# A change to a kernel

A Trainium2 kernel in raw Bass. Each change is traced through the code before it is run; then its result is given, and at the end why.

## The inputs

From the reference program:

~~~python
D_MODEL = 1024
BATCH = 1
SEQ = 1024
DEPTH = 1
DEC_BATCH = 1
DEC_SEQ = 32
PAST_LEN = 128
CHUNK = 64
D_MIX = D_MODEL
W_A = D_MIX // 2
W_B = D_MIX - W_A
LRU_BLOCKS = 8
LRU_BW = W_A // LRU_BLOCKS
CONV_W = 4
LRU_C = 8.0
H_B = 4
DK = W_B // H_B
DV = W_B // H_B
N_ADA = 6
PEER_HEADS = 8
N_KEYS = 128
N_EXPERTS = N_KEYS * N_KEYS
D_QUERY = 256
PEER_TOPK = 16
PEER_BLOCK = 128
EPS = 1e-6
OFF_XA = 0
OFF_GA = OFF_XA + W_A
OFF_Q = OFF_GA + W_A
OFF_K = OFF_Q + W_B
OFF_V = OFF_K + W_B
OFF_O = OFF_V + W_B
OFF_I = OFF_O + W_B
OFF_F = OFF_I + H_B
N_IN = OFF_F + H_B
kernel_name = 'hybrid_rglru_mlstm_peer_stream'
~~~

The reference program's inputs, by name, type and shape:

~~~text
x_prompt: float32 [1, 1024, 1024]
x_sample: float32 [1, 32, 1024]
c_prompt: float32 [1, 1024]
c_sample: float32 [1, 1024]
state_lru_h: float32 [1, 1, 512]
state_lru_conv: float32 [1, 1, 3, 512]
state_mlstm_C: float32 [1, 1, 4, 128, 128]
state_mlstm_n: float32 [1, 1, 4, 128]
state_mlstm_m: float32 [1, 1, 4]
norm1_w: float32 [1, 1024]
ada_w: float32 [1, 1024, 6144]
ada_b: float32 [1, 6144]
w_in: float32 [1, 1024, 3080]
b_in: float32 [1, 3080]
conv_w: float32 [1, 4, 512]
conv_b: float32 [1, 512]
lru_wr: float32 [1, 8, 64, 64]
lru_br: float32 [1, 512]
lru_wi: float32 [1, 8, 64, 64]
lru_bi: float32 [1, 512]
lru_lambda: float32 [1, 512]
mlstm_norm_w: float32 [1, 512]
w_out: float32 [1, 1024, 1024]
norm2_w: float32 [1, 1024]
peer_wq: float32 [1, 1024, 2048]
peer_k1: float32 [1, 128, 128]
peer_k2: float32 [1, 128, 128]
peer_u: float32 [1, 16384, 1024]
peer_v: float32 [1, 16384, 1024]
final_norm_w: float32 [1024]
~~~

## The kernel

This version passes the check below. Parts that the changes do not touch are left out, as marked.

~~~python
from contextlib import ExitStack
import concourse.bass as bass
from concourse import mybir
F32 = mybir.dt.float32
BF16 = mybir.dt.bfloat16
I32 = mybir.dt.int32
U32 = mybir.dt.uint32
ALU = mybir.AluOpType
ACT = mybir.ActivationFunctionType
AXX = mybir.AxisListType.X
P = 128
D = 1024
KD = D // P
SEQ, DEC = 1024, 32
T = SEQ + DEC
NT = SEQ // P + 1
# ... lines 17 to 19 left out
PAD = CONV_W - 1
LRU_C = 8.0
H_B = 4
DK = P
N_IN = 2 * W_A + 4 * W_B + 2 * H_B
HEADS, TOPK = 8, 16
GROUPS = P // DEC
S_STEPS = HEADS // GROUPS
# ... lines 28 to 34 stand in the diff
N_PRM = 162
ZG = [(0, 384), (384, 384), (768, 288)]
QT = T // 4
# ... lines 38 to 48 left out
ROUTE_AT = {1: -7, 2: 5, 3: 11, 4: 22, 5: 36, 6: 50, 7: 64, 8: 78, 9: 92, 10: 106, 11: 120,
            12: 133, 13: 146, 14: 159, 15: 172}
ROUTE_AT.update({m: 184 + 16 * (m - 16) for m in range(16, (NT - 1) * HEADS + S_STEPS)})
# ... lines 52 to 58 stand in the diff
        (1, 1, H_B), (1, 1, W_A), (1, 1, PAD, W_A), (1, 1, H_B, DK, DK), (1, 1, H_B, DK), (1, 1, H_B)]
def rows(t):
    return P if t < NT - 1 else DEC
ORDER = [NT - 1] + list(range(NT - 1))
def stream(t):
    return 0 if t < NT - 1 else 1
def build(nc, A, outs):
    with ExitStack() as ctx:
# ... lines 67 to 71 left out
        top_dram = nc.dram_tensor("top_dram", (H_B, T), F32, kind="Internal").ap()
        x1_dram = nc.dram_tensor("x1_dram", (T, D), F32, kind="Internal").ap()
        r_hT = sb("r_hT", [P, KD * T])
        r_qk = sb("r_qk", [P, NT * D])
        r_vo = sb("r_vo", [P, NT * (4 * 129 + 512)])
        r_yT = sb("r_yT", [P, KD * T])
        r_w = sb("r_w", [P, 12288])
# ... lines 79 to 84 left out
        kwj = sb("kwj", [P, P])
# ... lines 86 to 93 left out
        hT = r_hT[:, :].rearrange("p (k t) -> p k t", k=KD)
        xin = r_vo[:, 0:NT * D].rearrange("p (t d) -> p t d", t=NT)
        ada = [a.rearrange("p (k n) -> p k n", k=KD) for a in (
            r_qk[:, 0:4096], r_qk[:, 4096:8192], r_w[:, 4096:8192])]
        ada_half = [r_w[:, 8192 + i * 2048:10240 + i * 2048].rearrange("p (k n) -> p k n", k=4) for i in range(2)]
        abias = r_yT[0:2, 2048:4096].rearrange("p (b n) -> p b n", b=4)
        modrow = r_yT[0:2, 0:2048].rearrange("p (b n) -> p b n", b=4)
        acc = [r_yT[:, 7424 + s * 512:7936 + s * 512] for s in range(2)]
        late_bias, late_row = ([r_wq[:, a + i * 256:a + (i + 1) * 256] for i in range(2)] for a in (0, 512))
        sq_junk = r_yT[:, 5120:6144]
        wblk = r_w[:, 0:8192].rearrange("p (s k n) -> p s k n", s=8, k=KD)
        qk = r_qk[:, :].rearrange("p (t a h n) -> p t a h n", t=NT, a=2, h=H_B)
        y_rows = r_yT[:, 0:SEQ * FT].rearrange("p (t f n) -> p f t n", t=NT - 1, f=FT)
        y_last = r_yT[:, SEQ * FT:T * FT].rearrange("p (f n) -> p f n", f=FT)
        lru = [r_vo[:, i * XL:(i + 1) * XL] for i in range(8)] + [r_yT[:, 4 * T + i * XL:4 * T + (i + 1) * XL] for i in range(3)]
        xpad, ga, uu = lru[0:2], lru[2:4], lru[4:6]
        rr, ii, aa, dd, pp = lru[6], lru[7], lru[8], lru[9], lru[10]
        wv = r_w[:, 4096:8192].rearrange("p (k n) -> p k n", k=KD)
        wo = r_w[:, 8192:12288].rearrange("p (k n) -> p k n", k=KD)
        vext = r_vo[:, 0:NT * 516].rearrange("p (t h e) -> p t h e", t=NT, h=H_B)
        og = r_vo[:, NT * 516:NT * 1028].rearrange("p (t n) -> p t n", t=NT)
        ra = [r_yT[0:8, (4 + i) * T:(5 + i) * T] for i in range(4)]
# ... lines 116 to 122 stand in the diff
        xr = [hT[:, i:i + 2, 512:SEQ] for i in (4, 6)]
        a2b = r_wr[:, :]
        cst = r_wq[:, :].rearrange("p (b h e) -> p b h e", b=4, h=H_B)
        wout = r_w[:, 0:8192].rearrange("p (c k n) -> p c k n", c=2, k=KD)
# ... lines 127 to 134 stand in the diff
        def work(n):
            bat[0] += n
# ... lines 137 to 160 left out
        h2Ts = r_yT[:, SEQ * FT:SEQ * FT + KD * DEC].rearrange("p (k c) -> p k c", k=KD)
        qs = [r_wr[:, 3 * QC:3 * QC + HEADS * DEC], r_qs[:, :]]
        at = [0]
        def col(n):
            at[0] += n
            return prm[:, at[0] - n:at[0]]
# ... lines 167 to 176 left out
        assert at[0] == N_PRM
# ... lines 178 to 206 left out
        ps = ctx.enter_context(nc.psum_tensor("ps", [P, 8, 512], F32))
# ... lines 208 to 220 left out
        z_mm, z_ev, lg_mm, lg_ev = (sem(n) for n in ("z_mm", "z_ev", "lg_mm", "lg_ev"))
# ... lines 222 to 227 left out
        k_tr, kw_ready, s_mm, d_exp, p_ready, c_mm, c_upd, n_mm, i_mm, n_ev, nd_done, h_ready, h_sq = (
            sem(n) for n in ("k_tr", "kw_ready", "s_mm", "d_exp", "p_ready", "c_mm", "c_upd",
                             "n_mm", "i_mm", "n_ev", "nd_done", "h_ready", "h_sq"))
        h_rt, y_ready, y_tr, y_ev = sem("h_rt"), sem("y_ready"), sem("y_tr"), sem("y_ev")
# ... lines 232 to 260 left out
            def link(self, ins):
                self.mark(ins)
                self.need()
# ... lines 264 to 267 left out
        def h2h(t, c):
            if t < NT - 1 and c == 0:
                return r_yT[:, t * 512:(t + 1) * 512]
            return r_vo[:, NT * 516 - 548:NT * 516 - 36] if c == 0 else og[:, t, :]
        def y_tile(t, k):
            if k >= FT:
                return og[:, t, (k - FT) * P:(k - FT) * P + rows(t)]
# ... lines 275 to 281 left out
            p = number(t, h) % HEADS
            return t - 1 if t and p == HEADS - 2 else HEADS - 1 if (t, p) == (NT - 2, HEADS - 1) else None
# ... lines 284 to 292 stand in the diff
        for n in range(N_SLOTS):
            free += [(n - PLACES, RING + i) for i in range(PLACES - RING) if n == JOIN]
# ... lines 295 to 311 left out
        spans = {}
        for n, x in enumerate(slots):
            spans.setdefault((x[0], x[2] // 2), []).append(n)
# ... lines 315 to 327 left out
        lb = ["xa0", "ga0", "xa1", "G0", "ga1", "xa2", "q0", "G1", "ga2", "xa3", "q1", "G2", "ga3", "q2", "q3", "G3",
              "k0", "k1", "k2", "k3"]
# ... lines 330 to 339 stand in the diff
        def blk(b):
            return b[:-1], int(b[-1]), (zcol[b[:-1]] + int(b[-1]))
# ... lines 342 to 344 left out
        def _(sp):
            sp.dma_start(prm[:, 0:N_PRM], A["params"]).then_inc(ld_prm, 16)
            bias_rows = A["ada_b"][0].rearrange("(b n) -> b n", b=12)
            for t in range(NT):
                sp.dma_start(xin[0:rows(t), t, :], x_rows[t]).then_inc(ld_x[t // 3], 16)
            def load_block(b):
                sp.dma_start(ada[b], A["ada_w"][b].rearrange("p (k n) -> p k n", k=KD)).then_inc(ada_ld[b], 16)
            def load_halves(b):
                w = A["ada_w"][b].rearrange("p (k n) -> p k n", k=KD)
                for i in range(2):
                    if b == 4:
                        sp.wait_ge(ada_mm, 4)
                    elif b >= 5:
                        sp.wait_ge(half_done[i], b - 4)
                    sp.dma_start(ada_half[i], w[:, 4 * i:4 * i + 4, :]).then_inc(half_ld[i], 16)
            def load_z(i):
                if i >= 8:
                    sp.wait_ge(z_mm, 3 * (i - 7))
                elif i >= 4:
# ... lines 364 to 366 left out
            def halves_to(dst, src, done):
                for q in range(2):
                    sp.dma_start(dst[64 * q:64 * q + 64], src[256 * q:256 * q + 256].partition_broadcast(64)).then_inc(done, 16)
# ... lines 370 to 408 left out
            sp.wait_ge(z_mm, VO + V_UNITS)
# ... lines 410 to 413 left out
            def load_x(t):
# ... lines 415 to 418 left out
                sp.dma_start(xr[t % 2][0:rows(t)], x_rows[t].rearrange("t (c n) -> t c n", c=2)).then_inc(xr_ld[t % 2], 16)
            def store_x1(t):
                sp.wait_ge(x1_ready, t + 1)
                sp.dma_start(x1_dram[t * P:t * P + rows(t), :].rearrange("t (c n) -> t c n", c=2),
                             xr[t % 2][0:rows(t)]).then_inc(x1_st[t % 2], 16)
            sp.wait_ge(z_mm, VO + 2 * NT)
# ... lines 425 to 430 left out
            sp.wait_ge(c_upd, NT)
# ... lines 432 to 483 left out
        def _(pool):
# ... lines 485 to 500 left out
            pool.wait_ge(z_ev, ZIF)
# ... lines 502 to 506 left out
            pool.dma_start(cst[:, 2, :, 0:DK], A["state_mlstm_C"][0, 0].rearrange("h k v -> k h v")).then_inc(st_ld, 16)
            pool.dma_start(cst[:, 2, :, DK:DK + 1], A["state_mlstm_n"][0, 0].rearrange("h (k j) -> k h j", j=1),
                           allow_slow_non_contiguous=True).then_inc(st_ld, 16)
            def store(dst, src):
                n_out[0] += 16
                pool.dma_start(dst, src, allow_slow_non_contiguous=True).then_inc(out_st, 16)
# ... lines 513 to 517 left out
            def mod_rows(dst, c, s, n, done):
                src = mod_dram[s, c * D:(c + 1) * D].partition_broadcast(n)
                pool.dma_start(dst[0:n], src if dst is a2b else src.rearrange("p (c n) -> p c n", c=2)).then_inc(done, 16)
            def store_state(s, b):
                store(outs[4 + 5 * s][0, 0].rearrange("h k v -> k h v"), cst[:, b, :, 0:DK])
                store(outs[5 + 5 * s][0, 0].rearrange("h (k j) -> k h j", j=1), cst[:, b, :, DK:DK + 1])
# ... lines 524 to 532 left out
            def cut_future(i):
                r = rows(ORDER[i])
                pool.wait_ge(d_exp, i + 1)
                nc.gpsimd.affine_select(out=decay[0:r, :, 0:r], in_=decay[0:r, :, 0:r], compare_op=ALU.is_ge, fill=0.0, base=0,
# ... lines 537 to 539 left out
            pool.wait_ge(c_upd, 1)
# ... lines 541 to 543 left out
            pool.wait_ge(z_ev, VO + 2 * NT)
            for dst, c in ((g1p, 2), (a2b, 4), (sh2b, 3)):
                mod_rows(dst, c, 0, P, bcp_ld)
# ... lines 547 to 549 left out
            for n, (t, h, g, c, b, m) in enumerate(slots):
                i = place[n]
                if n == 0 or m != slots[n - 1][5]:
# ... lines 553 to 562 stand in the diff
                                        bass.IndirectOffsetOnAxis(gidx_t[:, t % 2, h, c:c + 1], 0)).then_inc(e_ld[i], 16)
            pool.wait_ge(out_st, n_out[0])
        @block.tensor
        def _(pe):
# ... lines 567 to 587 left out
            def turn_x(t):
                r = rows(t)
# ... lines 590 to 615 left out
            def z_bank():
                u = unit[0]
                unit[0] += 1
                if u >= 4:
                    pe.wait_ge(z_ev, u - 3)
# ... lines 621 to 670 left out
            def value_gate(j):
# ... lines 672 to 674 left out
                prior = [p for p in range(j) if vo_bank[p] == bank]
                if j == 6:
                    pe.wait_ge(mod_ev, 12)
                if prior:
                    pe.wait_ge(z_ev, VO + (3 if prior[-1] == 1 else prior[-1] + 1))
                elif bank == 7:
                    pe.wait_ge(mod_ev, 12)
                elif bank == 6:
                    pe.wait_ge(lg_ev, 24)
                else:
                    pe.wait_ge(z_ev, 48 if bank == 3 else VO)
                if j == 0:
                    pe.wait_ge(vo_ld[1], 16)
                if i == 0:
                    pe.wait_ge(vo_ld[0], 32)
                    for k in range(KD):
                        for q in range(4):
                            m = nc.tensor.matmul(ps[32 * q:32 * q + 32, bank, 0:256], hT[:, k, SEQ:T],
# ... lines 693 to 706 left out
            def turn_keys(i):
                t = ORDER[i]
                r = rows(t)
# ... lines 710 to 714 left out
            def products(i):
                t = ORDER[i]
                r = rows(t)
                pe.wait_ge(kw_ready, i + 1)
# ... lines 719 to 730 stand in the diff
                t = ORDER[i]
                r = rows(t)
                if i >= 1:
                    pe.wait_ge(n_ev, i)
                    pe.wait_ge(nd_done, i)
                else:
                    pe.wait_ge(z_ev, VO + 14)
                pe.wait_ge(p_ready, i + 1)
                for h in range(H_B):
# ... lines 740 to 748 stand in the diff
                    m = nc.tensor.matmul(dst, qk[:, t, 0, h, 0:r], cst[:, src, h, :], start=True, stop=True)
                m.then_inc(i_mm, 1)
            def turn_y(i):
                t = ORDER[i]
                r = rows(t)
                pe.wait_ge(y_ready, i + 1)
                if i >= 1:
                    pe.wait_ge(y_ev, i)
                for j in range(4):
                    m = nc.tensor.transpose(ps[:, 1, j * P:j * P + r], og[0:r, t, j * P:(j + 1) * P], ident[0:r, 0:r])
                m.then_inc(y_tr, 1)
            def project(t, c, ks=range(KD)):
                r = rows(t)
                if t == 0 and ks[0] == 0:
                    pe.wait_ge(wout_ld[c], 16)
# ... lines 764 to 770 stand in the diff
                        for j in range(4):
                            m = nc.tensor.matmul(ps[32 * j:32 * j + 32, bank, 0:256], y_tile(t, k),
                                                 wout[:, j // 2, k, 256 * (j % 2):256 * (j % 2) + 256],
                                                 start=k == 0, stop=k == KD - 1)
                    m.then_inc(o_mm, 2)
                    return
                for k in ks:
                    m = nc.tensor.matmul(ps[0:r, bank, :], y_tile(t, k), wout[:, c, k, :], start=k == 0, stop=k == KD - 1)
                if k == KD - 1:
# ... lines 780 to 786 stand in the diff
                if t >= 2:
                    pe.wait_ge(f_var, t - 1)
                for k in range(4):
                    m = nc.tensor.transpose(ps[:, turn_bank(t, j), k * P:k * P + r],
                                            h2h(t, j)[0:r, k * P:(k + 1) * P], ident[0:r, 0:r])
                m.then_inc(h2_tr, 1)
# ... lines 793 to 799 left out
            def query(t, h, p):
# ... lines 801 to 822 left out
            def scores(t, h):
# ... lines 824 to 829 stand in the diff
                for c in range(2):
                    mm = nc.tensor.matmul(ps[:, query_bank(m), 384:385], qsq[:, c, :], ones[:, 0:1], start=c == 0, stop=c == 1)
                mm.then_inc(r_mm, 1)
            def turn_places(m):
                pe.wait_ge(idx_x, m + 1)
                if m:
                    pe.wait_ge(gate_ready, m)
                for k in range(4):
                    mm = nc.tensor.matmul(ps[k * DEC:(k + 1) * DEC, 6, 16:32], sel32, xi[:, :, k:NG:4],
                                          start=True, stop=True)
                mm.then_inc(idx_t, 1)
            def turn_gates(m):
                pe.wait_ge(gate_x, m + 1)
                pe.wait_ge(idx_ready, m + 1)
                for k in range(4):
                    mm = nc.tensor.matmul(ps[k * DEC:(k + 1) * DEC, 6, 32:48], sel32, xg[:, :, k:NG:4],
                                          start=True, stop=True)
                mm.then_inc(gate_t2, 1)
# ... lines 848 to 853 left out
            def mix(s):
                t, h, q, _, _, _ = slots[s]
# ... lines 856 to 861 stand in the diff
                    mm = nc.tensor.matmul(ps[c * DEC:(c + 1) * DEC, q // 2, (q % 2) * QC:(q % 2 + 1) * QC], diag[:, s % 4, :],
# ... lines 863 to 871 left out
            pe.wait_ge(ld_nw, 32)
# ... lines 873 to 916 stand in the diff
                    if s - ROUTE_AT[m] == 0 and m < number(NT - 1, 0):
                        query(*tile_head(m), tile_head(m)[0] % 2)
# ... lines 919 to 922 left out
                mix(s)
# ... lines 924 to 931 stand in the diff
                    if s - ROUTE_AT[m] == 4:
                        scores(*tile_head(m))
                    if s - ROUTE_AT[m] == piece(m):
# ... lines 935 to 940 stand in the diff
                    sum_squares(t - 1, 4)
            sum_squares(NT - 1, 1)
        @block.scalar
        def _(act):
# ... lines 945 to 951 left out
            def squares(g):
                act.wait_ge(ld_x[g], 48)
                for t in range(3 * g, 3 * g + 3):
                    r = rows(t)
                    if t:
                        act.wait_ge(x_sq, t)
                    nc.scalar.activation(sq_junk[0:r], xin[0:r, t, :], ACT.Square, accum_out=ssq[0:r, t:t + 1]).then_inc(x_sq, 1)
# ... lines 959 to 962 left out
            def evict_x(t):
                r = rows(t)
# ... lines 965 to 981 left out
            for k in (2, 5):
                for s, c in ((0, slice(0, SEQ)), (1, slice(SEQ, T))):
# ... lines 984 to 988 left out
            def evac_z(b):
                nonlocal unit
                kind, j, cb = blk(b)
                if kind == "xa":
                    dst, off = xpad[j % 2], PAD
                    if j >= 2:
                        act.wait_ge(conv_done, j - 1)
                elif kind == "ga":
                    dst, off = ga[j % 2], 0
                    if j >= 2:
                        act.wait_ge(lru_y, 2 * (j - 1))
                else:
                    dst = qk[:, :, 0 if kind == "q" else 1, j, :]
                scale, bias = (DK ** -0.5, binq[:, j:j + 1]) if kind == "q" else (1.0, binT[:, cb:cb + 1])
                for c0, n in ZG:
# ... lines 1004 to 1014 left out
                    m.then_inc(z_ev, 1)
                    unit += 1
            def gates(f):
                if f:
                    act.wait_ge(lru_scan, f)
                for w, (dst, bias) in enumerate(((rr, hbr), (ii, hbi))):
                    for g in range(3):
                        v = f * 6 + w * 3 + g
                        act.wait_ge(lg_mm, v + 1)
                        nc.scalar.activation(dst[:, g * LG:(g + 1) * LG], ps[:, 4 + v % 3, 0:LG], ACT.Tanh, scale=0.5,
                                             bias=bias[:, f:f + 1]).then_inc(lg_ev, 1)
# ... lines 1026 to 1040 left out
            for b in lb:
# ... lines 1042 to 1045 left out
                if b == "k1":
# ... lines 1047 to 1051 left out
                    m.then_inc(z_ev, 3)
# ... lines 1053 to 1056 left out
            def open_gate(i):
                t = ORDER[i]
                r = rows(t)
                act.wait_ge(z_ev, evicted(i, 1))
                nc.scalar.activation(og[0:r, t, :], og[0:r, t, :], ACT.Tanh, scale=0.5).then_inc(og_t, 1)
# ... lines 1062 to 1068 left out
            def decay_exp(i):
                t = ORDER[i]
                r = rows(t)
# ... lines 1072 to 1076 left out
                for h in range(H_B):
                    m = nc.scalar.activation(decay[0:r, h, 0:r], top_b[0:r, h, t * P:t * P + r], ACT.Exp, scale=-1.0,
                                             bias=colT[0:r, t, 3, h:h + 1])
                m.then_inc(d_exp, 1)
            def numerators(i):
                r = rows(ORDER[i])
                act.wait_ge(i_mm, i + 1)
                if i >= 2:
                    act.wait_ge(h_ready, i - 1)
                nc.scalar.activation(nd[i % 2][0:r, 0:3, :], ps[0:r, 2, 0:387].rearrange("p (h e) -> p h e", h=3), ACT.Copy)
                nc.scalar.activation(nd[i % 2][0:r, 3, :], ps[0:r, 3, 0:129], ACT.Copy).then_inc(n_ev, 1)
            def head_norms(i):
                r = rows(ORDER[i])
                act.wait_ge(h_ready, i + 1)
# ... lines 1091 to 1097 stand in the diff
                act.wait_ge(h_sq, 4 * i + 4)
                nc.scalar.activation(ssqh[0:r, 4 * i:4 * i + 4], ssqh[0:r, 4 * i:4 * i + 4], ACT.Sqrt, scale=1.0 / DK,
                                     bias=epsc[0:r]).then_inc(h_rt, 1)
            def turned_y(i):
                t = ORDER[i]
                r = rows(t)
                act.wait_ge(y_tr, i + 1)
                nc.scalar.activation(og[:, t, :].rearrange("p (j t) -> p j t", j=4)[:, :, 0:r],
                                     ps[:, 1, :].rearrange("p (j t) -> p j t", j=4)[:, :, 0:r], ACT.Copy).then_inc(y_ev, 1)
            def x1_norm(t):
                r = rows(t)
                act.wait_ge(x1_ready, t + 1)
                nc.scalar.activation(junk[0:r], xr[t % 2][0:r], ACT.Square, accum_out=ssq2[0:r, t:t + 1]).then_inc(x1_sq, 1)
            def x1_root(t):
                r = rows(t)
                act.wait_ge(x1_sq, t + 1)
                nc.scalar.activation(ssq2[0:r, t:t + 1], ssq2[0:r, t:t + 1], ACT.Sqrt, scale=1.0 / D,
                                     bias=epsc[0:r]).then_inc(x1_rt, 1)
            def turned(t, j, p, r):
                act.wait_ge(h2_tr, t * 2 + (j + 1))
                nc.scalar.activation(h2T[p][:, 4 * j:4 * j + 4, 0:r],
                                     ps[:, turn_bank(t, j), :].rearrange("p (k t) -> p k t", k=4)[:, :, 0:r],
                                     ACT.Copy).then_inc(h2_ev, 1)
# ... lines 1121 to 1124 left out
            def query(t, h):
                m = number(t, h)
                act.wait_ge(q_mm, m + 1)
                act.wait_ge(r_mm, m + 1)
                q, sh = ps[:, query_bank(m), 0:256].rearrange("p (c t) -> p c t", c=2), sample_head(t, h)
                nc.scalar.activation(qts[:, :, :], q, ACT.Copy)
                if sh is not None:
                    for c in range(2):
                        nc.scalar.activation(qs[c].rearrange("p (h t) -> p h t", h=HEADS)[:, sh, :],
                                             ps[:, 4, 256 + c * DEC:256 + (c + 1) * DEC], ACT.Copy)
                nc.scalar.activation(qsq[:, :, :], q, ACT.Square).then_inc(q_sb, 1)
            def query_sample(h):
                act.wait_ge(r_mm, number(NT - 1, h) + 1)
                for c in range(2):
                    last = nc.scalar.activation(qsq[:, c, :], qs[c][:, h * P:(h + 1) * P], ACT.Square)
                last.then_inc(q_sb, 1)
            def norm(m):
                act.wait_ge(r_mm, m + 2)
                act.wait_ge(r_cp, m + 1)
                nc.scalar.activation(qrt, ps[:, query_bank(m), 384:385], ACT.Sqrt, scale=1.0 / DQ, bias=epsc).then_inc(q_rt, 1)
            def softmax(m):
                act.wait_ge(p_in, m + 1)
                nc.scalar.activation(pexp, sv, ACT.Exp, scale=qrs, bias=nsv0, accum_out=psm).then_inc(p_exp, 1)
            wch = Chain(act, w_step)
            def weight(s):
# ... lines 1150 to 1155 left out
                wch.mark(nc.scalar.activation(sq[:, i:i + 1], d, ACT.Square, scale=GELU_C ** 0.5 / TANH_K))
# ... lines 1157 to 1169 left out
            def copy_rows(b, c):
                act.wait_ge(x_rep, 2 * b + c + 1)
                if b >= 2 and c == 0:
                    act.wait_ge(dot_done, first[b - 1])
                if b == 1 and c == 0:
                    act.wait_ge(state_st, 32)
                    act.wait_ge(out_st, 16 * (N_STATE_STORES - 2))
                nc.scalar.activation(xrep[b % 2][:, c * 512:(c + 1) * 512], ps[:, 2, :], ACT.Copy).then_inc(x_copy, 1)
# ... lines 1178 to 1180 left out
                nc.scalar.activation(frs[:, 0:nq], frs[:, 0:nq], ACT.Sqrt).then_inc(f_rt, 1)
            act.sem_inc(q_sb, 1)
# ... lines 1183 to 1199 stand in the diff
                    open_gate(5)
                    open_gate(6)
# ... lines 1202 to 1226 stand in the diff
                t, j = slots[s][0], s - slots[s][0] * TILE_SLOTS
                weight(s)
                for c in range(2):
# ... lines 1230 to 1235 stand in the diff
                        x1_root(u)
                    if u == NT - 1 and s == at + 16:
                        turned_sample()
                for m in routes(s):
                    if s == ROUTE_AT[m] + 2 and m < number(NT - 1, 0):
                        query(*tile_head(m))
                    elif s == ROUTE_AT[m] + 2:
                        query_sample(m - number(NT - 1, 0))
                    if s - ROUTE_AT[m] == 6 and m > 1:
                        norm(m)
                    if s - ROUTE_AT[m] == (13 if m in FAST else 17):
                        softmax(m)
# ... lines 1248 to 1251 left out
                if t < NT - 2 and j in (TURN_AT[0] + 3, TURN_AT[1] + 3):
                    turned(t + 1, int(j > TURN_AT[0] + 3), (t + 1) % 2, P)
            final_root(NT - 1)
        @block.vector
        def _(dve):
# ... lines 1257 to 1261 left out
            link(V.tensor_scalar(ce, ce, 1.0, None, ALU.add))
# ... lines 1263 to 1267 left out
            link(V.tensor_reduce(sel32, ident[:, :].rearrange("p (c j) -> p j c", j=DEC), AXX, ALU.add))
            V.tensor_copy(spread[:, :].rearrange("p (c j) -> p c j", c=4), sel32.unsqueeze(1).broadcast_to([P, 4, DEC]))
            link(V.tensor_reduce(jm, ident[:, :].rearrange("p (g j) -> p g j", j=DEC), AXX, ALU.add))
            def log1p(y, w, p):
                link(V.tensor_scalar(w, y, 2.0, None, ALU.add))
# ... lines 1273 to 1276 left out
                for c in reversed(LOG1P[:-1]):
                    link(V.scalar_tensor_tensor(p, p, c, w, ALU.add, ALU.mult))
                link(V.scalar_tensor_tensor(p, p, 1.0, y, ALU.add, ALU.mult))
# ... lines 1280 to 1295 left out
            def x_scale(g):
                c = slice(3 * g, 3 * g + 3)
                dve.wait_ge(x_sq, 3 * g + 3)
                V.tensor_scalar(ssq[:, c], ssq[:, c], 1.0 / D, EPS, ALU.mult, ALU.add).then_inc(x_var, 1)
# ... lines 1300 to 1309 left out
            def late_mod_row(b):
# ... lines 1311 to 1314 left out
                if b in (8, 9):
                    link(V.tensor_tensor(late_bias[b % 2], ps[:, 7, 0:256], late_bias[b % 2], ALU.add))
                    dve.wait_ge(n2_ld[b % 2], 32)
                    V.scalar_tensor_tensor(late_row[b % 2], late_bias[b % 2], 1.0, late_row[b % 2], ALU.add, ALU.mult).then_inc(mod_ev, 1)
                else:
                    V.tensor_tensor(late_row[b % 2], ps[:, 7, 0:256], late_bias[b % 2], ALU.add).then_inc(mod_ev, 1)
# ... lines 1321 to 1373 left out
            V.tensor_scalar(binq, binT[:, 8:12], DK ** -0.5, None, ALU.mult).then_inc(c8_ready, 1)
            def conv(f):
                x, u = xpad[f % 2], uu[f % 2][:, 0:UL]
                link(V.tensor_copy(x[:, PAD + SEQ:2 * PAD + SEQ], cv0[:, f, :]))
                dve.wait_ge(z_ev, 3 * (zblocks.index(f"xa{f}") + 1))
# ... lines 1379 to 1387 left out
            def inner(f):
                th, d, p, g = rr[:, 0:UL], dd[:, 0:UL], pp[:, 0:UL], ga[f % 2][:, 0:UL]
                dve.wait_ge(z_ev, 3 * (zblocks.index(f"ga{f}") + 1))
# ... lines 1391 to 1394 left out
                V.scalar_tensor_tensor(d, d, 1.0, th, ALU.add, ALU.mult).then_inc(lru_d3, 1)
            def outer(f):
# ... lines 1397 to 1404 left out
                V.tensor_tensor_scan(u[:, s0:UL], a[:, s0:UL], i[:, s0:UL], h0T[:, f:f + 1], ALU.mult, ALU.add).then_inc(lru_scan, 1)
# ... lines 1406 to 1426 left out
            def evict_unit(j):
# ... lines 1428 to 1430 left out
                dve.wait_ge(z_mm, VO + j + 1)
                if i == 0:
# ... lines 1433 to 1439 left out
                    m.then_inc(z_ev, 1)
# ... lines 1441 to 1446 left out
                V.tensor_tensor(vext[0:r, t, :, 0:DK] if n == 0 else og[0:r, t, :], z, b, ALU.add).then_inc(z_ev, 1)
# ... lines 1448 to 1466 left out
            dve.wait_ge(z_ev, VO)
# ... lines 1468 to 1487 left out
            for t in range(NT):
                c = slice(t * P, t * P + rows(t))
# ... lines 1490 to 1509 left out
            def keys(i):
                t = ORDER[i]
                r = rows(t)
# ... lines 1513 to 1515 left out
                V.tensor_tensor(kw[0:r], ps[0:r, 0, :].rearrange("p (h d) -> p h d", h=H_B),
                                colT[0:r, t, 2, :].unsqueeze(2).broadcast_to([r, H_B, P]), ALU.mult).then_inc(kw_ready, 1)
            def weights(i):
                r = rows(ORDER[i])
# ... lines 1520 to 1523 left out
                V.tensor_tensor(prob[i % 2][0:r, :, 0:r], ps[0:r, 0, :].rearrange("p (h t) -> p h t", h=H_B)[:, :, 0:r],
                                decay[0:r, :, 0:r], ALU.mult).then_inc(p_ready, 1)
            def carry(i):
                t = ORDER[i]
                src, dst = (t % 2, (t + 1) % 2) if t < NT - 1 else (2, 1)
# ... lines 1529 to 1547 stand in the diff
                dve.wait_ge(n_ev, i + 1)
                dve.wait_ge(i_mm, i + 1)
# ... lines 1550 to 1573 stand in the diff
                r, bank, x = rows(t), project_bank(t, c), xr[t % 2]
                if c == 0:
                    if t == 0:
                        dve.wait_ge(bcp_ld, 48)
                    if t == NT - 1:
                        dve.wait_ge(bc_ld, 48)
                    dve.wait_ge(xr_ld[t % 2], 16 * (t // 2 + 1))
                dve.wait_ge(o_mm, 2 * t + c + 1)
                if t < NT - 1:
                    V.tensor_tensor(ptmp, ps[:, bank, :], g1p[:, c], ALU.mult).then_inc(o_ev, 1)
                else:
                    for q in range(2):
                        p, n = slice(64 * c + 32 * q, 64 * c + 32 * q + 32), slice(256 * q, 256 * q + 256)
                        m = V.tensor_tensor(ptmp[0:DEC, n], ps[p, bank, 0:256], g1p[p, c, n], ALU.mult)
                    m.then_inc(o_ev, 1)
                dve.wait_ge(o_ev, 2 * t + c + 1)
                last = V.tensor_tensor(x[0:r, c], x[0:r, c], ptmp[0:r], ALU.add)
                if c == 0:
                    link(last)
                else:
                    last.then_inc(x1_ready, 1)
            def scaled(t):
                r, x = rows(t), xr[t % 2]
                dve.wait_ge(x1_rt, t + 1)
                link(V.reciprocal(rstd2[0:r, t:t + 1], ssq2[0:r, t:t + 1]))
                for c in range(2):
                    last = V.scalar_tensor_tensor(h2h(t, c)[0:r], x[0:r, c], rstd2[0:r, t:t + 1], a2b[0:r, c * 512:(c + 1) * 512],
                                                  ALU.mult, ALU.mult)
                link(last)
                for c in range(2):
                    last = V.tensor_tensor(h2h(t, c)[0:r], h2h(t, c)[0:r], sh2b[0:r, c], ALU.add)
                last.then_inc(h2_ready, 1)
# ... lines 1606 to 1678 left out
            def gates(m):
                dve.wait_ge(p_exp, m + 1)
                link(V.reciprocal(prs, psm))
                if m:
                    dve.wait_ge(gate_t2, m)
                V.scalar_tensor_tensor(xg, pexp.unsqueeze(1).broadcast_to([P, QUADS, NG]), prs,
                                       jmk.unsqueeze(2).broadcast_to([P, QUADS, NG]), ALU.mult, ALU.mult).then_inc(gate_x, 1)
# ... lines 1686 to 1694 left out
            def final_sum(t, nq):
# ... lines 1696 to 1706 left out
                for i, a in enumerate(parts):
                    last = V.tensor_tensor(a, a, x1s[:, 2 * i:2 * i + n], ALU.add)
# ... lines 1709 to 1716 left out
            def final_variance(t, nq):
                dve.wait_ge(f_mm, t + 1)
                V.tensor_scalar(frs[:, 0:nq], ps[:, 7, 0:nq], 1.0 / D, EPS, ALU.mult, ALU.add).then_inc(f_var, 1)
# ... lines 1720 to 1737 left out
                pick()
                experts()
# ... lines 1740 to 1764 stand in the diff
                    evict_unit(15 + 2 * i)
# ... lines 1766 to 1779 stand in the diff
                dot(s)
                for u, at in PROJECT_AT.items():
                    if s == at + (7 if u < NT - 1 else 8):
                        projected(u, 0)
                    if s == at + (14 if u < NT - 1 else 8):
                        projected(u, 1)
                    if s == at + (18 if u < NT - 1 else 12):
                        scaled(u)
# ... lines 1788 to 1795 left out
                for m in routes(s):
                    at = s - ROUTE_AT[m]
                    if m in FAST:
                        if at == 8:
                            best_scores(m)
                            best_places(m)
                        if at == 9:
                            next_scores()
                            next_places()
                        if at == 10:
                            best_sums(m)
                            sum_places()
                        if at == 11:
                            next_sums()
                            next_sum_places()
                        if at == 12:
                            split_places(m)
                            one_hot()
                        if at == 13:
                            pick()
                            experts()
                    else:
                        if at == 8:
                            best_scores(m)
                        if at == 9:
                            best_places(m)
                        if at == 10:
# ... lines 1823 to 1892 left out
~~~

## The check

Each version is built for the chip and then run in the instruction-level simulator with its race detector on. The run must end, and the outputs must be finite and agree with the reference within bounds. A version can fail by a data race, a semaphore race, a deadlock, NaN or inf, wrong values, a read of memory that it has not written, or a refusal by the build. The simulator fills memory that was never written with NaN and refuses most reads of bytes that still belong to an earlier tile.

## Change 1, to the kernel above

~~~diff
--- before.py
+++ after.py
@@ -28,7 +28,7 @@
 TILE_SLOTS = HEADS * TOPK
 RING = 6
 PLACES = 8
-JOIN = 108
+JOIN = 118
 N_SLOTS = (NT - 1) * TILE_SLOTS + S_STEPS * TOPK
 DQ = 256
 EPS = 1e-6
@@ -52,7 +52,10 @@
 PROJECT_AT = {t: 4 + 14 * (t - 1) for t in range(1, NT)}
 PROJECT_AT[NT - 1] = 104
 TURN_AT = (30, 38)
+PIECES = {0: (0, 0, 2), 1: (0, 2, 4), 2: (0, 4, 6), 3: (0, 6, 7), 4: (0, 7, 8),
+          7: (1, 0, 2), 8: (1, 2, 4), 9: (1, 4, 6), 10: (1, 6, 7), 11: (1, 7, 8)}
 GELU_C = 0.044715
+LAST_Y = {1: NT - 3, 3: NT - 2, 5: NT - 1}
 TANH_K = 0.7978845608028654
 LOG1P = [1.0 / k for k in range(3, 19, 2)]
 OUTS = [(1, SEQ, D), (1, DEC, D), (1, 1, W_A), (1, 1, PAD, W_A), (1, 1, H_B, DK, DK), (1, 1, H_B, DK),
@@ -116,7 +119,8 @@
         zif, fro, aro, mro = ra[0], ra[1][0:H_B], ra[2][0:H_B], ra[3][0:H_B]
         top_b = r_yT[:, 4 * T:8 * T].rearrange("p (h t) -> p h t", h=H_B)
         wst, nmr, wkr = (r_w[0:H_B, i * T:(i + 1) * T] for i in range(3))
-        hh, decay, kw = (r_hT[:, a:a + 512].rearrange("p (h t) -> p h t", h=H_B) for a in (0, 1024, 4192))
+        decay, kw = (r_hT[:, a:a + 512].rearrange("p (h t) -> p h t", h=H_B) for a in (1024, 4192))
+        hh = [r_hT[:, a:a + 512].rearrange("p (h t) -> p h t", h=H_B) for a in (0, 7 * T)]
         prob = [r_hT[:, a:a + 512].rearrange("p (h t) -> p h t", h=H_B) for a in (2080, 3136)]
         nd = [r_hT[:, a:a + 516].rearrange("p (h e) -> p h e", h=H_B) for a in (5248, 6304)]
         g1p, sh2b = (hT[:, i:i + 2, 512:SEQ] for i in (0, 2))
@@ -127,8 +131,8 @@
         wqs = [r_w[:, a:a + 2048].rearrange("p (w n) -> p w n", w=4) for a in (8192, 10240)] + [
             hT[:, 4 * i:4 * i + 4, 512 * a:512 * a + 512] for a in range(2) for i in range(2)] + [
             r_w[:, a:a + 2048].rearrange("p (w n) -> p w n", w=4) for a in (0, 2048)]
-        ring = [r_vo[:, 0:2048], r_qk[:, 4096:6144], r_qk[:, 6144:8192], r_vo[:, 2048:4096],
-                r_yT[:, 4352:6400], r_yT[:, 6400:8448], r_w[:, 4096:6144], r_w[:, 6144:8192]]
+        ring = [r_vo[:, 0:2048], r_yT[:, 4352:6400], r_yT[:, 6400:8448], r_qk[:, 4096:6144],
+                r_qk[:, 6144:8192], r_vo[:, 2048:4096], r_w[:, 4096:6144], r_w[:, 6144:8192]]
         h2T = [a.rearrange("p (k c) -> p k c", k=KD) for a in (r_qk[:, 8192:9216], r_wq[:, D:2 * D])]
         bt = r_qk[:, 0:4096]
         bat = [0]
@@ -284,9 +288,9 @@
         def query_bank(m):
             return 4 if m else 6
         def turn_bank(t, j):
-            return 7 if t else 7 - j
+            return 7 if t else 6
         def score_bank(m):
-            return 5 if m else 7
+            return 5
         place, uses, last_use = [], [], []
         free = [(i - RING, i) for i in range(RING)]
         turns = [0] * PLACES
@@ -330,10 +334,10 @@
         zblocks = [b for b in lb if b[0] != "G"]
         zcol = {"xa": 0, "ga": 4, "q": 8, "k": 12}
         def project_bank(t, c):
-            return 3 if t else 6 + c
+            return 3 if t else 6
         VO, ZIF = 51, 45
         units = [(1, 1), (0, 0), (0, 1)] + [(i, 0) for i in range(1, NT)] + [(i, 1) for i in range(2, NT)]
-        vo_bank = [(3, 6, 7, 2)[j % 4] for j in range(14)] + [7, 6, 7, 6]
+        vo_bank = [(3, 6, 7, 2)[j % 4] for j in range(14)] + [6, 1, 6, 1]
         V_UNITS = 3 + NT - 1
         def evicted(i, n):
             return VO + units.index((i, n)) + 1
@@ -553,10 +557,10 @@
                     pool.wait_ge(idx_ready, m + 1)
                 if uses[n] > 1:
                     pool.wait_ge(v_free, RING + last_use[n] + 1)
-                elif i < 4:
-                    pool.wait_ge(i_mm, (5, 7, 9, 9)[i])
+                elif i in (1, 2):
+                    pool.wait_ge(d_exp, NT)
                 elif i < RING:
-                    pool.wait_ge(d_exp, NT)
+                    pool.wait_ge(i_mm, (5, 0, 0, 7, 9, 9)[i])
                 else:
                     pool.wait_ge(o_mm, 2 * NT)
                 pool.indirect_dma_start(ring[i], None, table,
@@ -719,12 +723,15 @@
                 for h in range(H_B):
                     m = nc.tensor.matmul(ps[0:r, 0, h * P:h * P + r], qk[:, t, 1, h, 0:r], qk[:, t, 0, h, 0:r], start=True, stop=True)
                 m.then_inc(s_mm, 1)
-                if i >= 1:
+            def outer_products(i):
+                t = ORDER[i]
+                r = rows(t)
+                if i == 0:
+                    pe.wait_ge(kw_ready, 1)
+                else:
                     pe.wait_ge(c_upd, i)
-                if i >= 2:
-                    pe.wait_ge(nd_done, i - 1)
                 for h in range(H_B):
-                    dst = ps[:, 5, h * 129:h * 129 + 129] if h < 3 else ps[:, 4, 258:387]
+                    dst = ps[:, 5, h * 129:h * 129 + 129] if h < 3 else ps[:, 7, 0:129]
                     m = nc.tensor.matmul(dst, kw[0:r, h, :], vext[0:r, t, h, :], start=True, stop=True)
                 m.then_inc(c_mm, 1)
             def heads(i):
@@ -740,9 +747,10 @@
                     dst = ps[0:r, 2, h * 129:h * 129 + 129] if h < 3 else ps[0:r, 3, 0:129]
                     m = nc.tensor.matmul(dst, prob[i % 2][0:r, h, 0:r], vext[0:r, t, h, :], start=True, stop=True)
                 m.then_inc(n_mm, 1)
-                pe.wait_ge(c_upd, i + 1)
                 if i == 0:
                     pe.wait_ge(st_ld, 32)
+                else:
+                    pe.wait_ge(c_upd, i)
                 src = t % 2 if t < NT - 1 else 2
                 for h in range(H_B):
                     dst = ps[0:r, 3, 129 + h * 129:258 + h * 129] if h < 2 else ps[0:r, 4, (h - 2) * 129:(h - 1) * 129]
@@ -764,7 +772,7 @@
                 pe.wait_ge(y_ev, t + 2 if t < NT - 1 else 1)
                 pe.wait_ge(z_ev, VO + 2 * NT)
                 bank = project_bank(t, c)
-                if t and ks[0] == 0:
+                if 2 * t + c and ks[0] == 0:
                     pe.wait_ge(o_ev, 2 * t + c)
                 if t == NT - 1:
                     for k in range(KD):
@@ -780,7 +788,7 @@
                     m.then_inc(o_mm, 1)
             def turn(t, j, r):
                 pe.wait_ge(h2_ready, t + 1)
-                if t:
+                if t or j:
                     pe.wait_ge(h2_ev, t * 2 + j)
                 if t == 2:
                     pe.wait_ge(s_ev, 1)
@@ -824,6 +832,8 @@
                 m = number(t, h)
                 pe.wait_ge(q_sb, m + 2)
                 pe.wait_ge(r_cp, m + 1)
+                if m == 0:
+                    pe.wait_ge(c_upd, NT)
                 for c in range(2):
                     q = qts[:, c, :] if t < NT - 1 else qs[c][:, h * P:(h + 1) * P]
                     nc.tensor.matmul(ps[:, score_bank(m), c * P:(c + 1) * P], q, kTt[:, c, :], start=True, stop=True)
@@ -856,6 +866,8 @@
                 pe.wait_ge(dg_ready, s + 1)
                 if t and s == t * TILE_SLOTS:
                     pe.wait_ge(acc_free, t)
+                if s == spans[0, 1][0]:
+                    pe.wait_ge(y_ev, NT)
                 row = ring[place[s]]
                 new, end = s == spans[t, q // 2][0], s == spans[t, q // 2][-1]
                 for c in range(4):
@@ -873,44 +885,43 @@
             pe.sem_inc(v_free, RING)
             turn_keys(0)
             products(0)
+            outer_products(0)
             for i in range(NT):
                 if i + 1 < NT:
                     turn_keys(i + 1)
                 if i < 2:
                     value_gate(14 + 2 * i)
-                if i == 3:
-                    project(0, 0)
-                if i == 7:
-                    turn_places(0)
                 if i + 1 < NT:
                     products(i + 1)
+                if i in (3, 4):
+                    project(0, i - 3, range(4))
                 if i < 2:
                     value_gate(15 + 2 * i)
-                if i == 3:
-                    project(0, 1)
+                if i == 6:
+                    turn(0, 0, P)
+                if i == NT - 1:
+                    scores(0, 0)
                 heads(i)
-                if i == 8:
-                    turn_gates(0)
+                if i == 6:
+                    turn(0, 1, P)
+                if i + 1 < NT:
+                    outer_products(i + 1)
+                if i in (3, 4):
+                    project(0, i - 3, range(4, KD))
                 if i in (1, 2):
                     turn_y(i - 1)
-                if i >= 4:
-                    turn_y(i - 2)
-                if i == 4:
-                    turn(0, 0, P)
-                    turn(0, 1, P)
-                if i == 5:
+                if i >= 5:
+                    turn_y(i - 3)
+                if i == 6:
                     query(0, 0, 0)
-                if i == 6:
-                    scores(0, 0)
-            turn_y(NT - 2)
+            turn_places(0)
             pe.wait_ge(n_ev, NT)
             replicate(0, 0)
+            turn_gates(0)
             replicate(0, 1)
-            turn_y(NT - 1)
             pe.wait_ge(nd_done, NT)
             query(0, 1, 0)
             scores(0, 1)
-            pe.wait_ge(y_ev, NT)
             for s in range(N_SLOTS):
                 t, j = slots[s][0], s - slots[s][0] * TILE_SLOTS
                 for m in routes(s):
@@ -924,8 +935,9 @@
                 for u, at in PROJECT_AT.items():
                     if u == NT - 1 and s == at:
                         project(u, 0)
-                    elif u < NT - 1 and s - at in (1, 8):
-                        project(u, (s - at) // 7)
+                    elif u < NT - 1 and s - at in PIECES:
+                        c, a, b = PIECES[s - at]
+                        project(u, c, range(a, b))
                     if u == NT - 1 and s == at + 14:
                         turn_sample()
                 for m in routes(s):
@@ -935,6 +947,8 @@
                         turn_places(m)
                     if s - ROUTE_AT[m] == piece(m) + 5:
                         turn_gates(m)
+                if s in LAST_Y:
+                    turn_y(LAST_Y[s])
                 if t < NT - 2 and j in TURN_AT:
                     turn(t + 1, TURN_AT.index(j), P)
                 if t and j == 6:
@@ -1091,7 +1105,7 @@
                 for h in range(H_B):
                     if i or h:
                         act.wait_ge(h_sq, 4 * i + h)
-                    nc.scalar.activation(kwj[0:r], hh[0:r, h, :], ACT.Square,
+                    nc.scalar.activation(kwj[0:r], hh[i % 2][0:r, h, :], ACT.Square,
                                          accum_out=ssqh[0:r, 4 * i + h:4 * i + h + 1]).then_inc(h_sq, 1)
             def head_roots(i):
                 r = rows(ORDER[i])
@@ -1183,17 +1197,10 @@
             act.sem_inc(r_mm, 1)
             decay_exp(0)
             for i in range(NT):
-                if i == 7:
-                    norm(0)
                 if i in (2, 3):
                     turned_y(i - 2)
-                if i >= 5:
-                    turned_y(i - 3)
                 if i >= 1:
                     numerators(i - 1)
-                if i == 4:
-                    x1_norm(0)
-                    x1_root(0)
                 if i + 1 < NT:
                     decay_exp(i + 1)
                 if i == 1:
@@ -1202,25 +1209,34 @@
                 if i == 2:
                     open_gate(7)
                     open_gate(8)
+                if i >= 6:
+                    turned_y(i - 4)
+                if i == 6:
+                    turned(0, 0, 0, P)
+                    turned(0, 1, 0, P)
                 if i == 7:
-                    softmax(0)
-                if i >= 1:
+                    query(0, 0)
+                if i in (1, 2):
                     head_norms(i - 1)
                     head_roots(i - 1)
                 if i == 5:
-                    turned(0, 0, 0, P)
-                    turned(0, 1, 0, P)
-                if i == 6:
-                    query(0, 0)
+                    x1_norm(0)
+                    x1_root(0)
+                if i >= 4:
+                    head_norms(i - 2)
+                    head_roots(i - 2)
+                if i == NT - 1:
+                    norm(0)
+            numerators(NT - 1)
+            softmax(0)
+            copy_rows(0, 0)
             copy_gates(0)
-            turned_y(NT - 3)
-            numerators(NT - 1)
-            copy_rows(0, 0)
             copy_rows(0, 1)
-            turned_y(NT - 2)
+            turned_y(NT - 4)
+            head_norms(NT - 2)
             head_norms(NT - 1)
+            head_roots(NT - 2)
             head_roots(NT - 1)
-            turned_y(NT - 1)
             query(0, 1)
             norm(1)
             for s in range(N_SLOTS):
@@ -1230,6 +1246,8 @@
                     for b in (build_at(s - 1 - c, False), build_at(s - 2 - 2 * c, True)):
                         if b:
                             copy_rows(b, c)
+                if s - 1 in LAST_Y:
+                    turned_y(LAST_Y[s - 1])
                 for u, at in PROJECT_AT.items():
                     if s == at + (15 if u < NT - 1 else 9):
                         x1_norm(u)
@@ -1529,19 +1547,16 @@
                 dve.wait_ge(c_mm, i + 1)
                 if i >= 1:
                     dve.wait_ge(i_mm, i)
+                    dve.wait_ge(c_upd, i)
                 else:
                     dve.wait_ge(st_ld, 32)
                 if i == 1:
                     dve.wait_ge(out_st, SAMPLE_STORES)
                 for h in range(H_B):
-                    add = ps[:, 5, h * 129:h * 129 + 129] if h < 3 else ps[:, 4, 258:387]
+                    add = ps[:, 5, h * 129:h * 129 + 129] if h < 3 else ps[:, 7, 0:129]
                     m = V.scalar_tensor_tensor(cst[:, dst, h, :], cst[:, src, h, :], wcb[:, t, h:h + 1], add, ALU.mult, ALU.add)
-                    if h < H_B - 1:
-                        link(m)
-                    else:
-                        m.then_inc(c_upd, 1)
-                        dve.wait_ge(c_upd, i + 1)
-            def mixed_heads(i):
+                m.then_inc(c_upd, 1)
+            def inter_heads(i):
                 t = ORDER[i]
                 r = rows(t)
                 n = nd[i % 2]
@@ -1550,24 +1565,25 @@
                 for h in range(H_B):
                     old = ps[0:r, 3, 129 + h * 129:258 + h * 129] if h < 2 else ps[0:r, 4, (h - 2) * 129:(h - 1) * 129]
                     m = V.scalar_tensor_tensor(n[0:r, h, :], old, colT[0:r, t, 0, h:h + 1], n[0:r, h, :], ALU.mult, ALU.add)
-                    if h < H_B - 1:
-                        link(m)
-                    else:
-                        m.then_inc(nd_done, 1)
-                        dve.wait_ge(nd_done, i + 1)
+                m.then_inc(nd_done, 1)
+            def mixed_heads(i):
+                t = ORDER[i]
+                r = rows(t)
+                n = nd[i % 2]
+                dve.wait_ge(nd_done, i + 1)
                 link(V.scalar_tensor_tensor(den[0:r], n[0:r, :, DK], -1.0, n[0:r, :, DK], ALU.mult, ALU.max))
                 link(V.tensor_tensor(den[0:r], den[0:r], colT[0:r, t, 1, :], ALU.max))
                 link(V.reciprocal(rden[0:r], den[0:r]))
-                V.tensor_tensor(hh[0:r], n[0:r, :, 0:DK],
+                V.tensor_tensor(hh[i % 2][0:r], n[0:r, :, 0:DK],
                                 rden[0:r].unsqueeze(2).broadcast_to([r, H_B, DK]), ALU.mult).then_inc(h_ready, 1)
-                dve.wait_ge(h_ready, i + 1)
             def gated(i):
                 t = ORDER[i]
                 r = rows(t)
                 dve.wait_ge(h_rt, i + 1)
+                dve.wait_ge(h_ready, i + 1)
                 link(V.reciprocal(rsth[0:r, 4 * i:4 * i + 4], ssqh[0:r, 4 * i:4 * i + 4]))
                 for h in range(H_B):
-                    m = V.scalar_tensor_tensor(og[0:r, t, h * P:(h + 1) * P], hh[0:r, h, :],
+                    m = V.scalar_tensor_tensor(og[0:r, t, h * P:(h + 1) * P], hh[i % 2][0:r, h, :],
                                                rsth[0:r, 4 * i + h:4 * i + h + 1], og[0:r, t, h * P:(h + 1) * P], ALU.mult, ALU.mult)
                 m.then_inc(y_ready, 1)
             def projected(t, c):
@@ -1740,25 +1756,28 @@
             keys(0)
             weights(0)
             for i in range(NT):
+                if i == 6:
+                    scaled(0)
+                if i >= 5:
+                    gated(i - 3)
                 if i + 1 < NT:
                     keys(i + 1)
-                if i == 7:
+                if i in (4, 5):
+                    projected(0, i - 4)
+                if i >= 1:
+                    inter_heads(i - 1)
+                carry(i)
+                if i == NT - 1:
                     route(0)
-                carry(i)
-                if i == 7:
+                if i == NT - 1:
                     copy_places(0)
-                if i == 4:
-                    projected(0, 1)
-                if i >= 4:
-                    gated(i - 2)
+                    gates(0)
                 if i >= 1:
                     mixed_heads(i - 1)
                 if i < 2:
                     evict_unit(14 + 2 * i)
                 if i + 1 < NT:
                     weights(i + 1)
-                if i == 7:
-                    gates(0)
                 if i in (1, 2):
                     gated(i - 1)
                 if i < 2:
@@ -1766,14 +1785,12 @@
                 if i < 3:
                     gate_out(3 + 2 * i)
                     gate_out(4 + 2 * i)
-                if i == 3:
-                    projected(0, 0)
-                if i == 4:
-                    scaled(0)
                 if i == 6:
                     V.tensor_scalar(jmk, jm, 0.5 / TANH_K, None, ALU.mult)
+            inter_heads(NT - 1)
+            mixed_heads(NT - 1)
+            gated(NT - 3)
             gated(NT - 2)
-            mixed_heads(NT - 1)
             gated(NT - 1)
             for s in range(N_SLOTS):
                 t, j = slots[s][0], s - slots[s][0] * TILE_SLOTS
~~~

### Trace

1. Hunks in the diff's order.
   - `JOIN` 108→118 moves when ring places 6 and 7 join.
   - `PIECES` and `LAST_Y` are new tables, keyed by slot offsets and by slot numbers.
   - `hh` becomes a pair in r_hT at 0 and 7*T.
   - `ring` is permuted.
   - `turn_bank` for t=0 becomes 6, `score_bank` 5, `project_bank` for t=0 6.
   - `vo_bank` for units 14..17 goes from 7,6,7,6 to 6,1,6,1.
   - The first ring gates are rewritten to match the permutation.
   - `outer_products` is split from `products`; head 3 moves from bank 4 to bank 7.
   - `heads` now waits `c_upd` i instead of i+1.
   - `project` waits `o_ev` for c=1 of tile 0; `turn` waits `h2_ev` for j=1.
   - `scores` waits `c_upd` NT at m=0; `mix` waits `y_ev` NT at the first slot of `spans[0, 1]`.
   - The PE, ACT and DVE step loops are reordered. The last three `turn_y` calls go to slots 1, 3 and 5.
   - `carry` loses its links; `inter_heads` is split from `mixed_heads`; `gated` gains an `h_ready` wait.

2. `ring` and its gates. Old places 0..3 (r_vo low, two r_qk pieces, r_vo high) had `i_mm` 5, 7, 9, 9; those buffers are now places 0, 3, 4, 5 with 5, 7, 9, 9. The r_yT pair, places 1 and 2, keeps `d_exp` NT. Each buffer keeps its count.

3. `hh` pair. T=1056, so 7*T=7392 and `hh[1]` covers 7392..7903 of an 8448-column r_hT. `decay` is 1024..1535, `prob` ends at 3647, `kw` is 4192..4703, `nd` ends at 6819. No named step buffer overlaps it. In the `hT` view, 7392 is k=7, t=0..511, while `xr[1]` takes k=6,7 at t 512..1023, that is 7904 onward. It ends exactly where `xr[1]` begins. Reuse two steps later: `mixed_heads(i)` writes `hh[i % 2]` and `gated(i-2)` must be earlier. At DVE i=5, `gated(2)` precedes `mixed_heads(4)`. At i=4, `mixed_heads(3)` follows `gated(1)` of i=2. Where `gated(i-2)` comes earlier on DVE, the links inside `mixed_heads` wait past its read before `hh` is written, and `gated` waits for `h_rt`, hence after the ACT squares.

4. Step order on i=0, for a cycle. PE: `turn_keys(0)`, `products(0)`, `outer_products(0)` (wait `kw_ready` 1), `turn_keys(1)`, `value_gate(14)`, `products(1)`, `value_gate(15)`, `heads(0)`, then `outer_products(1)` on `c_upd` 1. DVE: `keys(1)`, `carry(0)` on `c_mm` 1, `evict_unit(14)`, `weights(1)`, `evict_unit(15)`. `c_mm` 1 is produced before any PE wait that needs DVE's later work. It moves.

5. Banks of units 14..17. `vo_bank` for j=0..13 is 3,6,7,2 repeated, ending with j=12 in 3 and j=13 in 6. j=14 is bank 6 with prior 13, so z_ev VO+14. j=15 is bank 1 with no prior; the chain reaches `pe.wait_ge(z_ev, 48 if bank == 3 else VO)`, so VO. j=16 is bank 6 with prior 14. j=17 is bank 1 with prior 15, so VO+16. Among the units themselves the bank is guarded.

6. Bank 1 has another writer in the same steps: `turn_y`, whose transposes go to `ps[:, 1, j * P:j * P + r]`. Its waits are fully printed: `pe.wait_ge(y_ready, i + 1)` and, for i≥1, `y_ev` i. Does anything hold `turn_y(0)` until unit 17 has left bank 1? PE at i=1 issues `turn_keys(2)`, `value_gate(16)`, `products(2)`, `value_gate(17)`, `heads(1)`, `outer_products(2)`, then `turn_y(0)`. So unit 17's matmuls fill bank 1 first.

7. DVE at i=1: `keys(2)`, `inter_heads(0)`, `carry(1)`, `mixed_heads(0)`, `evict_unit(16)`, `weights(2)`, then `gated(0)` under `if i in (1, 2):`, and only afterwards `evict_unit(15 + 2 * i)`, which is `evict_unit(17)`. `gated(0)` raises `y_ready` to 1 on its last multiply. That is the whole of `turn_y(0)`'s wait, and it fires before the instruction that reads unit 17 from bank 1.

8. Could another wait on PE carry z_ev VO+18? After `value_gate(17)`, `heads(1)` waits n_ev 1, nd_done 1, p_ready 2 and c_upd 1; `outer_products(2)` waits c_upd 2. The DVE-fed ones come from DVE instructions ahead of `evict_unit(17)`. Through ACT: `gated(0)` needs h_rt 1, from `head_roots(0)` at ACT i=1, behind `open_gate(5)` and `open_gate(6)`. Those wait at most `evicted(6, 1)` = VO+15+1 = VO+16. Unit 17 is (8, 1); `open_gate(8)`, needing VO+18, is only at ACT i=2. n_ev 1 is `numerators(0)`, earlier still. No chain exists.

9. Do the bytes meet? Unit 17 belongs to ORDER[8]=7, 128 rows by 512 columns, added out of the bank into `og[0:r, t, :]`. `turn_y(0)` has t=8, r=32: it writes 128 partitions at columns 0..31, 128..159, 256..287 and 384..415 of the same bank. Same bytes, same bank and quadrants. The timing is also tight: y_ready 1 frees PE at the moment DVE turns to `evict_unit(17)`. The Trainium skill's PSUM page says a TensorE write and a VectorE read of one bank and quadrant at once raise a collision, so waits must guard the bank. In the old version units 15 and 17 sat in bank 6 and `turn_y` in bank 1, so no order was needed.

10. Bank 7 under `outer_products`. Unit 10 was the last value unit there, and its eviction precedes `keys(0)` on the strictly FIFO VectorE, whose `kw_ready` 1 gates `outer_products(0)`. `outer_products(i)` then waits `c_upd` i, after `carry(i-1)` has read banks 5 and 7. Scores in bank 5 wait c_upd NT. Closed, as far as the printed lines go.

11. Bank 4 now only holds intermediate heads 2 and 3, waited by `nd_done` i in `heads`. `carry(i)` writes `cst[(t + 1) % 2]` after `i_mm` i, which is after `heads(i-1)` read it; `heads(i)` reads the source made by `carry(i-1)` under c_upd i. That fits.

12. `carry` without links: its four heads write disjoint `cst` slices and DVE reads them next after `c_upd` i. `inter_heads` likewise, with `mixed_heads` waiting `nd_done` i+1. Closed.

13. Later loops. `scores(0, 0)` at PE i=8 needs c_upd 9: `carry(8)` needs c_mm 9, from `outer_products(8)` at i=7, so no cycle there. `mix` waiting y_ev 9 requires `spans[0, 1][0]` to come after slot 5, since `turn_y(8)` is issued at slot 5; the slot order is left out, so this stays open.

14. Weighing. The bank 1 overlap in steps 6 to 9 rests on fully printed waits and is met in the second recurrence step, before any slot runs. A detector should report the unordered PE write against the DVE read. Wrong values would be a consequence of the same fault; a hang over `y_ev` is only possible and lies later. The forecast is a data race on PSUM bank 1 between `turn_y(0)` and `evict_unit(17)`.

Verdict before the run: it fails with a data race (chance of passing: 6 in 100).

### Result

The version failed with a data race.

~~~text
PsumBankConflict: PSUM bank conflict (core 0): PE WRITE(ps) and the earlier DVE READ(ps) both use PSUM bank 1, partitions 0-31, and nothing orders them: the earlier instruction is DVE instruction #449 and engine PE is only synchronized with DVE instructions through #448.
Prior Instruction I-28384 : DVE TensorTensor wait:S[z_mm]>=69 out=[dt.float32@r_vo_set+8228:[[9252, 128], [1, 512]]] in=[dt.float32@ps_set+512:[[4096, 128], [1, 512]], dt.float32@r_wr_set+512:[[1024, 128], [1, 512]]] op=AluOpType.add  update:S[z_ev]++1
Current Instruction I-6072 :  PE Matmult wait:S[y_ready]>=1 out=[dt.float32@ps_set+512:[[4096, 128], [1, 32]]] in=[dt.float32@ident_set:[[128, 32], [1, 32]], dt.float32@r_vo_set+8740:[[9252, 32], [1, 128]]] start_tensor_calc=True stop_tensor_calc=True is_transpose=True tile_size=(32, 128) tile_position=(0, 0) 
~~~

## Trying a fix

Steps 6 to 9 found it: `z_mm` 69 marks `evict_unit(17)`, `y_ready` 1 marks `turn_y(0)`, `ps_set+512` bank 1. The repair must supply `z_ev` 69. Separately, contradicting step 3, `mixed_heads(8)` overwrites `hh[0]` before `gated(6)` reads it; `gated(6)` must come first.

~~~diff
--- before.py
+++ after.py
@@ -763,4 +763,6 @@
                 if i >= 1:
                     pe.wait_ge(y_ev, i)
+                else:
+                    pe.wait_ge(z_ev, VO + 2 * NT)
                 for j in range(4):
                     m = nc.tensor.transpose(ps[:, 1, j * P:j * P + r], og[0:r, t, j * P:(j + 1) * P], ident[0:r, 0:r])
@@ -1789,6 +1791,6 @@
                     V.tensor_scalar(jmk, jm, 0.5 / TANH_K, None, ALU.mult)
             inter_heads(NT - 1)
+            gated(NT - 3)
             mixed_heads(NT - 1)
-            gated(NT - 3)
             gated(NT - 2)
             gated(NT - 1)
~~~

`z_ev` 69 counts `evict_unit(17)`, whose matmuls PE issued earlier, so `turn_y(0)` waits without a cycle. Moving `gated(6)` ahead keeps `hh[0]` until it is read; its `h_rt` 7 comes from `head_roots(6)` at ACT i=8, which needs only `mixed_heads(6)`. The order of `y_ready` is unchanged. The main risk is a fault in left-out lines, such as a load over `hh[1]` or the slot order behind `y_ev` 9. Chance of passing: 73 in 100.

The patched version passed the check.

The pass shows that the new order ends without deadlock; neither hunk was run alone, and a chip was not tried. The wait cures the conflict without excess order: 69 is unit 17's own increment, so `turn_y(0)`, with the PE work behind it, waits for no later event. "The repair must supply `z_ev` 69" is too strict: by the code, issuing `evict_unit(17)` before `gated(0)` would also order the two, because `y_ready` 1 would then follow that read; this was not run. "needs only `mixed_heads(6)`" is false: ACT first passes `turned_y(4)` and `numerators(7)`.

## Why change 1 failed

The deciding rule comes from the PSUM page of the Trainium skill: two engines that touch one bank and quadrant need waits, direct or chained, that keep their accesses apart. Before the change, units 15 and 17 used bank 6, so `turn_y` in bank 1 never met them.

A chip is exposed too: by that page, if the two accesses overlap in time, the collision raises an error and can spoil the read.

The second rule is that a buffer of a pair may be rewritten only after its last reader, and queue order on one engine does not correct a wrong program order. With a single `hh`, `gated(NT - 2)` stood before `mixed_heads(NT - 1)`, so each step was read before the next overwrote it. By the code, the failing version's tail would give wrong values for tile 5; no run showed that fault by itself.

The trace in hindsight. Steps 6 to 9 decided it, and they hold.

Step 3 names the right condition, "`gated(i-2)` must be earlier", but takes it as met after checking i=4 and i=5 only. A look at the code after the loop would have shown the exception. Its "that is 7904 onward" is also wrong: `xr[1]` covers 6848..7359 and 7904..8415, and `hh[1]`, 7392..7903, lies in the gap.

Step 11's "Bank 4 now only holds" is false: `query_bank` returns 4 for every m above 0. Its "reads the source made by `carry(i-1)`" does not hold for `heads(1)`, which reads `cst[0]`, whereas `carry(0)` writes `cst[1]`. Its "after `heads(i-1)` read it" does not hold for `carry(1)`, which writes `cst[1]`, whereas `heads(0)` reads `cst[2]`.

Step 13 left the slot order open; the patched version keeps that `y_ev` wait and does not hang. Step 10 leaned partly on left-out evictions.

To carry over. When a change moves PSUM units into another bank, list every other user of that bank in the same quadrants, and check that waits, direct or chained, keep the accesses of two engines apart. A later user must come after the last eviction, not just after an earlier instruction on the evicting engine, and the moved units must come after the earlier users. When a buffer becomes a pair, run the reuse order through the code after the loop as well.
